# A change to a kernel

A Trainium2 kernel in raw Bass. Each change is traced through the code before it is run; then its result is given, and at the end why.

## The inputs

From the reference program:

~~~python
D_MODEL = 1024
BATCH = 1
SEQ = 512
DEPTH = 2
DEC_BATCH = 8
DEC_SEQ = 8
PAST_LEN = 4096
PAGE_SIZE = 128
ROPE_THETA = 500000.0
NORM_EPS = 1e-6
NEG_INF = -1e30
N_MLA_LAYERS = (DEPTH + 1) // 2
N_SWA_LAYERS = DEPTH // 2
MLA_HEADS = 16
MLA_Q_LORA = 384
MLA_KV_LORA = 256
MLA_NOPE = 64
MLA_ROPE = 32
MLA_V = 64
MLA_QBLK = 128
MLA_SCALE = (MLA_NOPE + MLA_ROPE) ** -0.5
SWA_HEADS = 16
SWA_KV_HEADS = 4
SWA_GROUP = SWA_HEADS // SWA_KV_HEADS
SWA_HEAD_DIM = D_MODEL // SWA_HEADS
SWA_ROT = SWA_HEAD_DIM // 4
SWA_SCALE = SWA_HEAD_DIM ** -0.5
WINDOW = 128
PEER_HEADS = 8
PEER_N_KEYS = 128
PEER_N_EXPERTS = PEER_N_KEYS * PEER_N_KEYS
PEER_TOPK = 16
PEER_KEY_DIM = 256
PEER_HALF = PEER_KEY_DIM // 2
PEER_BLOCK = 64
kernel_name = 'hybrid_mla_swa_peer_adaln_step'
~~~

The reference program's inputs, by name, type and shape:

~~~text
x_prompt: float32 [1, 512, 1024]
x_sample: float32 [8, 8, 1024]
cache_mla_ckv: float32 [1, 320, 128, 256]
cache_mla_kpe: float32 [1, 320, 128, 32]
cache_swa_k: float32 [1, 8, 128, 4, 64]
cache_swa_v: float32 [1, 8, 128, 4, 64]
page_table: int32 [8, 32]
c_prompt: float32 [1, 1024]
c_sample: float32 [8, 1024]
ln1_g: float32 [2, 1024]
ln2_g: float32 [2, 1024]
w_mod: float32 [2, 1024, 6144]
b_mod: float32 [2, 6144]
mla_w_in: float32 [1, 1024, 672]
mla_q_norm: float32 [1, 384]
mla_kv_norm: float32 [1, 256]
mla_w_uq: float32 [1, 384, 1536]
mla_w_uk: float32 [1, 256, 16, 64]
mla_w_uv: float32 [1, 256, 16, 64]
mla_w_o: float32 [1, 1024, 1024]
swa_w_qkv: float32 [1, 1024, 1536]
swa_b_qkv: float32 [1, 1536]
swa_sinks: float32 [1, 16]
swa_w_o: float32 [1, 1024, 1024]
peer_w_q: float32 [2, 1024, 2048]
peer_sub_keys: float32 [2, 8, 2, 128, 128]
peer_u: float32 [2, 16384, 1024]
peer_v: float32 [2, 16384, 1024]
final_g: float32 [1024]
~~~

## The kernel

This version passes the check below. Parts that the changes do not touch are left out, as marked.

~~~python
from contextlib import ExitStack, contextmanager
import numpy as np
import concourse.bass as bass
from concourse import mybir
ALU = mybir.AluOpType
ACT = mybir.ActivationFunctionType
F32 = mybir.dt.float32
I32 = mybir.dt.int32
U32 = mybir.dt.uint32
AX_X = mybir.AxisListType.X
P = 128
D = 1024
DC = D // P
SEQ = 512
NTP = SEQ // P
NT = NTP + 1
DB = 8
DS = 8
NS = DB * DS
# ... lines 20 to 24 left out
H = 16
QL, KL, NOPE, ROPE = 384, 256, 64, 32
QH = NOPE + ROPE
MLA_SCALE = float(QH) ** -0.5
HD = 64
KVH = 4
GRP = H // KVH
ROT = HD // 4
SWA_SCALE = float(HD) ** -0.5
SWA_N = (H + 2 * KVH) * HD
PH, NK, TOPK, HALF = 8, 128, 16, 128
HK = PH * TOPK
# ... lines 37 to 46 left out
class Chain:
    def __init__(self, eng, done):
        self.eng, self.done, self.base, self.n = eng, done, 0, 0
    def round(self, base):
        self.base, self.n = base, 0
    def step(self, ins):
        ins.then_inc(self.done, 1)
        self.n += 1
        self.eng.wait_ge(self.done, self.base + self.n)
# ... lines 56 to 58 left out
    def end(self, per):
        assert self.n == per, (self.n, per)
        self.eng.wait_ge(self.done, self.base + self.n)
def wait_apart(eng, sem, value, settled):
    if isinstance(value, int):
        eng.wait_ge(sem, value)
        return
    value = eng.to_reg(value)
    eng.wait_ge(*settled)
    eng.wait_ge(sem, value)
def build(nc, a, o):
    with ExitStack() as ctx:
        def sbuf(stack, name, shape, dt=F32, side="left"):
            return stack.enter_context(nc.sbuf_tensor(name, shape, dt, side=side))
        live = []
        def sem(name):
            live.append(nc.alloc_semaphore(name=name))
            return live[-1]
# ... lines 77 to 89 left out
        sb = lambda name, shape, dt=F32: sbuf(ctx, name, shape, dt)
        psum = ctx.enter_context(nc.psum_tensor("bank", [P, 8, 512], F32))
        bank = [psum[:, i, :] for i in range(8)]
        x = sb("x", [P, NT, D])
        ident = sb("ident", [P, P])
        mod = [sb("mod_prompt", [P, 3 * D]), None]
        stat = sb("stat", [P, 6])
        rstd = sb("rstd", [P, 4])
        junk = sb("junk", [P, D])
        def tiles(eng, body):
            with eng.Fori(0, NTP) as t:
                body(t, 0)
            body(NTP, 1)
        landed = [nc.alloc_semaphore(name=f"rows_in{i}") for i in range(RING)]
# ... lines 104 to 114 stand in the diff
        renew_semaphores()
        final_norm(nc, a, o, sbuf, sem, x, stat, rstd, junk, tiles)
@contextmanager
def sample_modulation(sbuf, mod, n):
    with ExitStack() as s:
        mod[1] = sbuf(s, f"mod_sample{n}", [P, 3 * D])
        yield
        mod[1] = None
def setup(nc, a, sbuf, sem, bank, x, ident, cT, stat):
    s = ExitStack()
    c9 = sbuf(s, "c9", [DB + 1, D])
    e9 = sbuf(s, "e9", [DB + 1, D])
    loaded, c_in = sem("su_loaded"), sem("su_c_in")
    e_done, silu_done, cT_ps, cT_done = sem("su_e"), sem("su_silu"), sem("su_cT_ps"), sem("su_cT")
    with nc.Block() as block:
# ... lines 130 to 139 left out
        def _(act):
# ... lines 141 to 143 left out
            nc.scalar.copy(cT[:], bank[0][:, 0:DC * (DB + 1)].rearrange("p (c n) -> p c n", c=DC)).then_inc(cT_done, 1)
        @block.vector
        def _(dve):
            ch = Chain(dve, silu_done)
            nc.vector.memset(stat[:, 3:4], EPS)
            nc.vector.memset(stat[:, 4:6], -0.5)
            dve.wait_ge(e_done, 1)
            ch.step(nc.vector.tensor_scalar(e9[:], e9[:], 1.0, None, ALU.add))
            ch.step(nc.vector.reciprocal(e9[:], e9[:]))
            ch.inc(nc.vector.tensor_tensor(c9[:], c9[:], e9[:], ALU.mult))
        @block.tensor
        def _(pe):
            pe.wait_ge(silu_done, 3)
            for c in range(DC):
                last = pe.transpose(bank[0][:, c * (DB + 1):(c + 1) * (DB + 1)], c9[:, c * P:(c + 1) * P],
                                    ident[0:DB + 1, 0:DB + 1])
            last.then_inc(cT_ps, 1)
# ... lines 161 to 168 stand in the diff
    gain = sbuf(s, "mr_gain", [P, ROUNDS, 512])
    rows = sbuf(s, "mr_rows", [P, ROUNDS, 512])
    w_in = [[sem(f"mr_w_in{k}{j}") for j in range(STRIPS)] for k in range(2)]
    vec_in, S_ps, S_row, S_gain, S_st = [sem("mr_" + n) for n in "vec_in row_ps row gained stored".split()]
    def chunk(q):
        ls, n = divmod(q, 6)
        return ls, n, ls // 2, ls % 2
    scaled = [q for q in range(STRIPS * ROUNDS) if q % 6 in (2, 3)]
    strip = lambda j: slice(32 * j, 32 * j + N)
    with nc.Block() as block:
        @block.sync
        def _(sp):
            def load(r):
                for j in range(STRIPS):
                    ls, n, layer, sub = chunk(r * STRIPS + j)
                    src = a["w_mod"][layer][:, sub * 3 * D + n * 512:sub * 3 * D + (n + 1) * 512]
                    sp.dma_start(w[r % 2][j][:], src.rearrange("(c p) n -> p c n", p=P)).then_inc(w_in[r % 2][j], 16)
            load(0)
            for q in range(STRIPS * ROUNDS):
                ls, n, layer, sub = chunk(q)
                r, j = divmod(q, STRIPS)
                src = a["b_mod"][layer:layer + 1, sub * 3 * D + n * 512:sub * 3 * D + (n + 1) * 512]
                sp.dma_start(bias[strip(j), r, :], src.to_broadcast([N, 512])).then_inc(vec_in, 16)
                if q in scaled:
# ... lines 193 to 201 stand in the diff
                for j in range(STRIPS):
                    pe.wait_ge(w_in[r % 2][j], 16 * (r // 2 + 1))
                if r >= 2:
                    pe.wait_ge(S_row, STRIPS * (r - 1))
                for c in range(DC):
                    for j in range(STRIPS):
                        last = pe.matmul(bank[STRIPS * (r % 2) + j][strip(j), :], cT[:, c, :], w[r % 2][j][:, c, :],
                                         start=(c == 0), stop=(c == DC - 1))
                last.then_inc(S_ps, 1)
        @block.vector
        def _(dve):
            dve.wait_ge(vec_in, 16 * (STRIPS * ROUNDS + len(scaled)))
            for r in range(ROUNDS):
                dve.wait_ge(S_ps, r + 1)
                for j in range(STRIPS):
                    nc.vector.tensor_tensor(rows[strip(j), r, :], bank[STRIPS * (r % 2) + j][strip(j), :], bias[strip(j), r, :],
                                            ALU.add).then_inc(S_row, 1)
                dve.wait_ge(S_row, STRIPS * (r + 1))
                for j in range(STRIPS):
                    if r * STRIPS + j in scaled:
                        nc.vector.scalar_tensor_tensor(out=rows[strip(j), r, :], in0=rows[strip(j), r, :], scalar=1.0,
                                                       in1=gain[strip(j), r, :], op0=ALU.add, op1=ALU.mult).then_inc(S_gain, 1)
        @block.scalar
        def _(act):
            for r in range(ROUNDS):
                act.wait_ge(S_row, STRIPS * (r + 1))
                if any(q < STRIPS * (r + 1) for q in scaled):
                    act.wait_ge(S_gain, sum(q < STRIPS * (r + 1) for q in scaled))
                for j in range(STRIPS):
                    ls, n, layer, sub = chunk(r * STRIPS + j)
                    act.dma_start(mod_rows[:, ls, n * 512:(n + 1) * 512], rows[strip(j), r, :]).then_inc(S_st, 16)
            act.wait_ge(S_st, 16 * STRIPS * ROUNDS)
    s.close()
def load_modulation(nc, sem, mod, mod_rows, ls, kinds=(0, 1)):
    S_in = sem(f"lm{ls}_in")
    with nc.Block() as block:
        @block.sync
        def _(sp):
            if 0 in kinds:
                sp.dma_start(mod[0][:], mod_rows[0:1, ls, :].to_broadcast([P, 3 * D])).then_inc(S_in, 16)
            if 1 in kinds:
                for half in range(2):
                    sp.dma_start(mod[1][half * NS:(half + 1) * NS, :],
                                 mod_rows[1:DB + 1, ls, :].unsqueeze(1).to_broadcast([DB, DS, 3 * D])).then_inc(S_in, 16)
            sp.wait_ge(S_in, 16 * ((0 in kinds) + 2 * (1 in kinds)))
def rms(nc, rstd, stat, cols, added, count):
    n = cols.stop - cols.start
    nc.gpsimd.tensor_tensor(rstd[:, cols], stat[:, cols], stat[:, 3:4].to_broadcast([P, n]), ALU.add).then_inc(added, 1)
    nc.gpsimd.wait_ge(added, count)
    return nc.gpsimd.tensor_tensor(rstd[:, cols], rstd[:, cols], stat[:, 4:4 + n], ALU.pow)
def squares_of_tiles(nc, x, junk, squares, done):
    for t in range(NT):
        if t:
            nc.scalar.wait_ge(done, t)
        nc.scalar.activation(junk[:], x[:, t, :], ACT.Square, scale=D ** -0.5, accum_out=squares[:, t:t + 1]).then_inc(done, 1)
def rms_of_tiles(nc, rms_inv, squares, stat, squared, added, done):
    nc.gpsimd.wait_ge(squared, NT)
    nc.gpsimd.tensor_tensor(rms_inv[:], squares[:], stat[:, 3:4].to_broadcast([P, NT]), ALU.add).then_inc(added, 1)
    nc.gpsimd.wait_ge(added, 1)
    nc.gpsimd.tensor_tensor(rms_inv[:], rms_inv[:], stat[:, 4:5].to_broadcast([P, NT]), ALU.pow).then_inc(done, 1)
def norm_steps(nc, ch, x, mod, rstd, h, t, kind):
# ... lines 263 to 269 stand in the diff
    qlT = sbuf(kept, "qlT", [P, 2, DB, P], side="right")
    qpT = sbuf(kept, "qpT", [P, DB, P], side="right")
    s = ExitStack()
    o_tok = sbuf(s, "o_tok", [P, NTP, D])
    with ExitStack() as s0:
        ckv = sbuf(s0, "ckv", [P, NT, KL])
        ckvT = sbuf(s0, "ckvT", [P, 2, NT * P])
        kpe = sbuf(s0, "kpe", [P, NT, ROPE])
        wuk = sbuf(s0, "wuk", [P, 2, H * NOPE])
        wuv = sbuf(s0, "wuv", [P, 2, H * HD])
        kT = sbuf(s0, "kT", [QH, NT * P])
        q = sbuf(s0, "q", [P, NT, H * QH])
# ... lines 282 to 288 stand in the diff
    return ckvS, ckvTS, kpeT, qlT, qpT
def mla_project(nc, a, o, sbuf, sem, bank, x, ident, mod, stat, rstd, junk, tiles, q, ckv, ckvT, kpe, kT, wuk, wuv):
    s = ExitStack()
    ZN = QL + KL + ROPE
    w_in = sbuf(s, "mp_w_in", [P, DC, ZN])
    w_uq = sbuf(s, "mp_w_uq", [P, QL // P, H * QH])
    qn = sbuf(s, "mp_qn", [P, QL])
    kvn = sbuf(s, "mp_kvn", [P, KL])
    cos = sbuf(s, "mp_cos", [P, NT, ROPE])
    sin = sbuf(s, "mp_sin", [P, NT, ROPE])
    h = sbuf(s, "mp_h", [P, D])
    squares = sbuf(s, "mp_squares", [P, NT])
    rms_inv = sbuf(s, "mp_rms_inv", [P, NT])
    hT = sbuf(s, "mp_hT", [P, DC, P])
# ... lines 303 to 308 left out
    names = "w_in vec_in x_ss h_ready hT_ps hT_ready z_ps z_ss latT_ps latT_ready q_ps q_copied dve_step stored later kept x_rms z_rms first added rms_step"
    (S_w, S_vec, S_xss, S_h, S_hTps, S_hT, S_zps, S_zss, S_latTps, S_latT, S_qps, S_qcp, S_dve,
     S_st, S_later, S_kept, S_xr, S_zr, S_1, S_add, S_x2) = [sem("mp_s_" + n) for n in names.split()]
    HB = ROPE // 2
    LAT_AT, PER = 2 + 4, 2 + 4 + 4
    with nc.Block() as block:
        @block.sync
        def _(sp):
            sp.dma_start(qn[:], a["mla_q_norm"][0:1, :].to_broadcast([P, QL])).then_inc(S_vec, 16)
            sp.dma_start(kvn[:], a["mla_kv_norm"][0:1, :].to_broadcast([P, KL])).then_inc(S_vec, 16)
# ... lines 319 to 322 left out
            sp.dma_start(wuk[:], a["mla_w_uk"][0].rearrange("(c p) h n -> p c (h n)", p=P)).then_inc(S_later, 16)
            sp.dma_start(wuv[:], a["mla_w_uv"][0].rearrange("(c p) h n -> p c (h n)", p=P)).then_inc(S_later, 16)
# ... lines 325 to 332 left out
        def _(pool):
            nc.gpsimd.memset(rstd[:], 0.0).then_inc(S_1, 1)
            rms_of_tiles(nc, rms_inv, squares, stat, S_xss, S_x2, S_xr)
            def body(t, kind):
                wait_apart(pool, S_zss, 2 * t + 2, (S_1, 1))
                rms(nc, rstd, stat, slice(1, 3), S_add, t + 1).then_inc(S_zr, 1)
# ... lines 339 to 341 left out
            tiles(pool, body)
        @block.scalar
        def _(act):
            squares_of_tiles(nc, x, junk, squares, S_xss)
            def body(t, kind):
# ... lines 347 to 351 left out
                nc.scalar.activation(junk[:, 0:QL], bank[2][:, 0:QL], ACT.Square, scale=QL ** -0.5,
                                     accum_out=stat[:, 1:2]).then_inc(S_zss, 1)
                nc.scalar.activation(junk[:, QL:QL + KL], bank[3][:, 0:KL], ACT.Square, scale=KL ** -0.5,
                                     accum_out=stat[:, 2:3]).then_inc(S_zss, 1)
                act.wait_ge(S_latTps, t + 1)
                nc.scalar.copy(cqT[:], bank[4][:, 0:QL].rearrange("p (c n) -> p c n", c=QL // P)).then_inc(S_latT, 1)
                nc.scalar.copy(ckvT[:, :, bass.ds(t * P, P)],
                               bank[5][:, 0:KL].rearrange("p (c n) -> p c n", c=2)).then_inc(S_latT, 1)
                nc.scalar.copy(kT[NOPE:QH, bass.ds(t * P, P)], bank[5][NOPE:QH, KL:KL + P]).then_inc(S_latT, 1)
# ... lines 361 to 363 left out
            tiles(act, body)
        @block.vector
        def _(dve):
# ... lines 367 to 370 left out
            def rotate(src, dst, c, sn, n):
                A, B = ta[:, 0:n, :], tb[:, 0:n, :]
                ch.inc(nc.vector.tensor_tensor(A, src, c.to_broadcast([P, n, ROPE]), ALU.mult))
                ch.inc(nc.vector.tensor_tensor(B[:, :, 0:HB], src[:, :, HB:ROPE], sn[:, :, 0:HB].to_broadcast([P, n, HB]), ALU.mult))
                ch.step(nc.vector.tensor_tensor(B[:, :, HB:ROPE], src[:, :, 0:HB], sn[:, :, HB:ROPE].to_broadcast([P, n, HB]), ALU.mult))
                ch.inc(nc.vector.tensor_tensor(dst, A, B, ALU.add))
            normed = Chain(dve, S_h)
            def norm(t, kind):
                normed.round(2 * t)
                norm_steps(nc, normed, x, mod, rms_inv[:, bass.ds(t, 1)], h, t, kind)
            def body(t, next_kind):
                ch.round(t * PER)
                dve.wait_ge(S_zr, t + 1)
                ch.inc(nc.vector.scalar_tensor_tensor(out=cq[:], in0=bank[2][:, 0:QL], scalar=rstd[:, 1:2], in1=qn[:],
                                                      op0=ALU.mult, op1=ALU.mult))
                dve.wait_ge(S_kept, t + START)
                ch.inc(nc.vector.scalar_tensor_tensor(out=ks[:], in0=bank[3][:, 0:KL], scalar=rstd[:, 2:3], in1=kvn[:],
                                                      op0=ALU.mult, op1=ALU.mult))
# ... lines 389 to 399 left out
            with dve.Fori(0, NTP - 1) as t:
# ... lines 401 to 404 left out
        def _(pe):
            pe.wait_ge(S_w, 32)
            def body(t, kind):
# ... lines 408 to 414 left out
                for c in range(DC):
                    pe.matmul(bank[2][:, 0:QL], hT[:, c, :], w_in[:, c, 0:QL], start=(c == 0), stop=(c == DC - 1))
                for c in range(DC):
                    last = pe.matmul(bank[3][:, 0:KL + ROPE], hT[:, c, :], w_in[:, c, QL:ZN],
                                     start=(c == 0), stop=(c == DC - 1))
# ... lines 420 to 432 left out
            tiles(pe, body)
    s.close()
def attend(nc, sbuf, sem, bank, s, tag, rounds, units, scale, prep, v_of, out_of, sink_of=None):
    U = len(units)
    KMAX = max(u["n"] for u in units)
    SB = 3
    sets = prep["sets"]
# ... lines 440 to 442 left out
    bias = sbuf(s, tag + "bias", [P, U])
# ... lines 444 to 449 left out
    names = "scores_ps bias_ready probs_ready probsT_ps probsT_ready out_ps out_free dve_step"
    S_sc, S_bias, S_pr, S_ptps, S_pt, S_ops, S_ofree, S_dve = [sem(tag + n) for n in names.split()]
    sink = sink_of is not None
    PER = sum(len(u["masks"]) + (4 if sink else 2) for u in units)
    def all_rounds(eng, name, body):
        if sets == 1:
            with eng.Fori(0, rounds) as i:
                prep[name](eng, i, 0)
                body(i, lambda u: None)
            return
        def run(i, last):
            def amid(u):
                if u == 1:
# ... lines 463 to 473 stand in the diff
                amid(u)
        all_rounds(pool, "pool", body)
    def pe_body(pe):
        def body(i, amid):
            def scores(u):
                un = units[u]
                if u % (U // sets) == 0:
                    prep["ready"](pe, sets * i + u // (U // sets))
                pe.matmul(score_bank(u)[:, 0:un["n"]], un["q"], un["k"], start=True, stop=True).then_inc(S_sc, 1)
            def values(u):
                keys = units[u]["keys"]
                wait_apart(pe, S_ofree, i * U + u + 1, prep["settled"])
                wait_apart(pe, S_pt, i * U + u + 1, prep["settled"])
# ... lines 487 to 492 left out
            for u, un in enumerate(units):
# ... lines 494 to 496 left out
                for j in range(un["n"] // P):
                    last = pe.transpose(turned_bank(u)[:, j * P:(j + 1) * P], probs[u % SB][:, j * P:(j + 1) * P], prep["ident"])
                last.then_inc(S_ptps, 1)
                if u:
                    values(u - 1)
                amid(u)
            values(U - 1)
        all_rounds(pe, "pe", body)
    def act_body(act):
        def body(i, amid):
            for u, un in enumerate(units):
                wait_apart(act, S_bias, i * U + u + 1, prep["settled"])
                if sink:
                    nc.scalar.activation(esink[:, u:u + 1], sink_of(i, u), ACT.Exp, bias=bias[:, u:u + 1])
                nc.scalar.activation(probs[u % SB][:, 0:un["n"]], score_bank(u)[:, 0:un["n"]], ACT.Exp,
                                     bias=bias[:, u:u + 1], scale=scale, accum_out=total[:, u:u + 1]).then_inc(S_pr, 1)
                amid(u)
        all_rounds(act, "act", body)
# ... lines 515 to 521 stand in the diff
                dve.wait_ge(S_sc, i * U + u + 1)
                for cols, mask in un["masks"]:
                    ch.step(nc.vector.tensor_tensor(b[:, cols], b[:, cols], mask, ALU.add))
                ch.step(nc.vector.tensor_reduce(top[:, u:u + 1], b[:, 0:un["n"]], AX_X, ALU.max))
                if sink:
                    ch.step(nc.vector.tensor_scalar(top[:, u:u + 1], top[:, u:u + 1], scale, sink_of(i, u), ALU.mult, ALU.max))
                nc.vector.tensor_scalar(bias[:, u:u + 1], top[:, u:u + 1], -1.0 if sink else -scale, None,
                                        ALU.mult).then_inc(S_bias, 1)
            def outputs(u):
                dve.wait_ge(S_ops, i * U + u + 1)
                if sink:
                    ch.step(nc.vector.tensor_tensor(total[:, u:u + 1], total[:, u:u + 1], esink[:, u:u + 1], ALU.add))
                ch.step(nc.vector.reciprocal(inv[:, u:u + 1], total[:, u:u + 1]))
                nc.vector.tensor_scalar(out_of(i, u), out_bank[:, 0:HD], inv[:, u:u + 1], None, ALU.mult).then_inc(S_ofree, 1)
            biases(0)
            biases(1)
            for u, un in enumerate(units):
                if u + 2 < U:
                    biases(u + 2)
                dve.wait_ge(S_ptps, i * U + u + 1)
# ... lines 542 to 551 stand in the diff
    wks = sbuf(s, "at_wks", [P, 2, NOPE])
    qT = [sbuf(s, f"at_qT{i}", [QH, SEQ]) for i in range(2)]
    kTs = [kT, sbuf(s, "at_kT1", [QH, SEQ])]
    causal = sbuf(s, "at_causal", [P, P])
    S_in, S_copied, S_qkps, S_qk, S_vps, S_v = [sem("at_" + n) for n in "mask_in copied qk_ps qk_ready v_ps v_ready".split()]
    S_kpe = sem("at_kpe_copied")
    def pool_prep(pool, h, odd):
        pool.wait_ge(S_qkps, h + START)
        nc.gpsimd.tensor_copy(qs[:], q[:, 0:NTP, bass.ds(h * QH, QH)])
        nc.gpsimd.tensor_copy(wks[:], wuk[:, :, bass.ds(h * NOPE, NOPE)]).then_inc(S_copied, 1)
    def pe_prep(pe, h, odd):
        pe.wait_ge(S_copied, h + 1)
        for t in range(NTP):
            pe.transpose(bank[0][0:QH, t * P:(t + 1) * P], qs[:, t, :], ident[:])
        for c in range(2):
            last = pe.matmul(bank[1][0:NOPE, :], wks[:, c, :], ckvT[:, c, 0:SEQ], start=(c == 0), stop=(c == 1))
        last.then_inc(S_qkps, 1)
    def act_prep(act, h, odd):
        act.wait_ge(S_qkps, h + 1 + START)
        nc.scalar.copy(qT[odd][:], bank[0][0:QH, :]).then_inc(S_qk, 1)
# ... lines 572 to 588 stand in the diff
            nc.gpsimd.tensor_copy(kTs[1][NOPE:QH, :], kT[NOPE:QH, 0:SEQ]).then_inc(S_kpe, 1)
            pool.wait_ge(S_kpe, 1)
            pool.sem_inc(S_qkps, START)
            pool_body(pool)
        @block.tensor
        def _(pe):
            for kt in range(NTP):
                for half in range(2):
                    for c in range(2):
                        last = pe.matmul(bank[2 * (kt % 4) + half][:], ckvT[:, c, kt * P:(kt + 1) * P],
                                         wuv[:, c, half * 512:(half + 1) * 512], start=(c == 0), stop=(c == 1))
                    last.then_inc(S_vps, 1)
            pe.wait_ge(S_v, 8)
            pe.wait_ge(S_kpe, 1)
# ... lines 603 to 610 left out
        def _(dve):
            dve.wait_ge(S_in, 16)
            dve_body(dve)
    s.close()
def mla_sample_queries(nc, sbuf, sem, bank, ident, q, kpe, ckv, ckvT, wuk, qlT, qpT, kpeT, ckvS, ckvTS):
    s = ExitStack()
# ... lines 617 to 620 left out
    S_cp, S_ps, S_w, S_ps2, S_rd, S_qlps = [sem("sq_" + n) for n in "copied w_ps w_ready q_ps q_ready ql_ps".split()]
    S_out = sem("sq_out")
    with nc.Block() as block:
        @block.gpsimd
        def _(pool):
# ... lines 626 to 629 left out
            nc.gpsimd.tensor_copy(ckvTS[:], ckvT[:, :, SEQ:SEQ + NS])
        @block.tensor
        def _(pe):
            for j in range(H // 2):
                for c in range(2):
                    n = 2 * j + c
                    last = pe.transpose(bank[n // 4][:, (n % 4) * P:(n % 4 + 1) * P], wuk[:, c, j * P:(j + 1) * P], ident[:])
            last.then_inc(S_ps, 1)
# ... lines 638 to 646 left out
            for h in range(H):
                r = slice((h % 2) * NOPE, (h % 2 + 1) * NOPE)
# ... lines 649 to 653 left out
        def _(act):
            act.wait_ge(S_ps, 1)
# ... lines 656 to 672 left out
def project_out(nc, w_o, tag, sbuf, sem, bank, x, ident, mod, junk, n_tiles, o_tok):
    s = ExitStack()
    w = sbuf(s, tag + "w", [P, DC, D])
    oT = sbuf(s, tag + "oT", [P, DC, n_tiles * P])
    S_tps, S_t, S_yps, S_scaled, S_added = [sem(tag + n) for n in "oT_ps oT_ready y_ps scaled added".split()]
# ... lines 678 to 680 left out
    with nc.Block() as block:
        @block.sync
        def _(sp):
            src = w_o.rearrange("(c p) n -> p c n", p=P)
            for n in range(2):
                sp.dma_start(w[:, :, n * 512:(n + 1) * 512], src[:, :, n * 512:(n + 1) * 512]).then_inc(w_in[n], 16)
# ... lines 687 to 715 left out
        def _(dve):
            for t in range(n_tiles):
                if t:
                    dve.wait_ge(S_added, t)
                for n in range(2):
                    dve.wait_ge(S_yps, 2 * t + n + 1)
                    nc.vector.tensor_tensor(junk[:, n * 512:(n + 1) * 512], product_bank(t, n)[:],
                                            mod[t // NTP][:, 2 * D + n * 512:2 * D + (n + 1) * 512], ALU.mult).then_inc(S_scaled, 1)
                dve.wait_ge(S_scaled, 2 * t + 2)
                nc.vector.tensor_tensor(x[:, t, :], x[:, t, :], junk[:], ALU.add).then_inc(S_added, 1)
    s.close()
def experts(nc, a, o, sbuf, sem, bank, x, ident, mod, mod_rows, stat, rstd, junk, landed, psum, latent, o_rows, latent_rows):
# ... lines 728 to 734 left out
    load_modulation(nc, sem, mod, mod_rows, 1, kinds=(0,))
    peer_keys(nc, a, sbuf, sem, bank, x, ident, mod, stat, rstd, junk, NTP, NTP, 0, h2, None, best, key, ranks)
    expert_rows(nc, a, o, sbuf, sem, bank, x, ident, mod, mod_rows, junk, stat, h2, best, key, ranks, landed, psum, latent, o_rows, latent_rows)
    s.close()
def rank_head(nc, ch, settled, halves, ranks, hd):
    def ranked(ins):
        ch.inc(ins)
        wait_apart(ch.eng, ch.done, ch.base + ch.n, settled)
# ... lines 743 to 753 left out
    wait_apart(ch.eng, ch.done, ch.base + ch.n, settled)
def peer_keys(nc, a, sbuf, sem, bank, x, ident, mod, stat, rstd, junk, n_tiles, n_first, layer, h2, hT, best, key, ranks):
# ... lines 756 to 771 left out
    S_xss, S_hTps, S_hT, S_n, S_qps, S_q, S_sps, S_s, S_dve, S_xr, S_add, S_twin = [sem(tag + n) for n in names.split()]
# ... lines 773 to 778 left out
    with nc.Block() as block:
# ... lines 780 to 790 left out
        def _(pool):
            pool.wait_ge(S_xss, n_tiles)
            nc.gpsimd.tensor_tensor(rms_inv[:], squares[:], stat[:, 3:4].to_broadcast([P, n_tiles]), ALU.add).then_inc(S_add, 1)
            pool.wait_ge(S_add, 1)
            nc.gpsimd.tensor_tensor(rms_inv[:], rms_inv[:], stat[:, 4:5].to_broadcast([P, n_tiles]), ALU.pow).then_inc(S_xr, 1)
# ... lines 796 to 882 left out
AT = [sum(SLOTS_OF[:n]) for n in range(len(TILES) + 1)]
# ... lines 884 to 918 left out
def expert_rows(nc, a, o, sbuf, sem, bank, x, ident, mod, mod_rows, junk, stat, h2, best, key, ranks, landed, psum, latent, o_rows, latent_rows):
# ... lines 920 to 942 left out
    (S_uf, S_vf, S_g, S_c, S_d, S_out, S_rank, S_in, S_sub, S_exp, S_gate, S_wide) = [sem("px_" + n) for n in names.split()]
# ... lines 944 to 950 left out
    ckv, ckvT, kpeT, qlT, qpT = latent
    KR = 4
    PC = NG + 1
# ... lines 954 to 962 left out
    bias = sbuf(s, "px_bias", [P, 2, PC])
# ... lines 964 to 969 left out
    (S_pages, S_mask, S_ktps, S_kt, S_sc, S_bias, S_pr, S_ptps, S_pt, S_pps, S_pd, S_kd) = [sem("px_" + n) for n in names.split()]
    names = "join_ready wgt_ready joined latent_stored"
    (S_join, S_wgt, S_fin, S_olst) = [sem("px_" + n) for n in names.split()]
    qk = room[:, 0:2560].rearrange("p (t n) -> p t n", t=2)
    v_rows = room[:, 2560:3584].rearrange("p (t n) -> p t n", t=NTP)
    kT = room[:, 3584:4608].rearrange("p (c n) -> p c n", c=2)
# ... lines 976 to 1001 left out
    (S_wu, S_m1, S_m2, S_c2, S_st, S_gp, S_kst, S_sel) = [sem("px_" + n) for n in names.split()]
    names = "squares root rms diag xT_ps hT_ready z_out roped qT_ps qT_ready a_scores a_bias a_probs a_pT_ps a_pT a_out sinkb esink normed oT_ps oT_ready x_ready h2_ready h2T_ps h2T_ready"
    (S_ss, S_root, S_rm, S_dg, S_xt, S_ht, S_ze, S_rope, S_qt, S_qe, S_as, S_ab, S_ap, S_at, S_ae, S_av, S_sb, S_es, S_on, S_ot, S_oe, S_xo, S_h2, S_h2t, S_h2e) = [
        sem("pd_" + n) for n in names.split()]
    names = "q_ready scores_ps scores_ready tops_done"
    (S_kqe, S_ks, S_kse, S_ktop) = [sem("pk_" + n) for n in names.split()]
# ... lines 1008 to 1026 left out
    (S_oli, S_sm, S_olps, S_olT, S_ops, S_otok, S_sot, S_soT, S_sm2, S_sm3, S_sm4, S_twin, S_z, S_sqt, S_sqe, S_skps, S_skt, S_ssc, S_sbi, S_spr, S_spt, S_spe, S_so, S_sor, S_oin, S_sc2, S_srope, S_new) = [
        sem("ps_" + n) for n in names.split()]
# ... lines 1029 to 1042 left out
        for at, stage, wide_n, layer in keys_users():
# ... lines 1044 to 1051 left out
    with nc.Block() as block:
        @block.sync
        def _(sp):
            sp.dma_start(iota[:], a["k_iota"]).then_inc(S_in, 16)
            sp.dma_start(pair[:], a["k_pair"]).then_inc(S_in, 16)
# ... lines 1057 to 1068 left out
            def load_item(n):
# ... lines 1070 to 1073 left out
                if kind != "wuv":
# ... lines 1075 to 1077 left out
                    src = table.rearrange("(c p) n -> p c n", p=P)[:, 2 * g:2 * g + 2, block_ * 512:(block_ + 1) * 512]
                    sp.dma_start(dst[:, 0:D].rearrange("p (c n) -> p c n", c=2), src).then_inc(done, 16)
                if kind == "qkv":
                    sp.dma_start(dst[:, D:D + P], bqkv[:, j * P:(j + 1) * P].to_broadcast([P, P])).then_inc(done, 16)
# ... lines 1082 to 1090 left out
            def sample_rows(dst, ls, at, done):
                for half in range(2):
                    sp.dma_start(dst[half * NS:(half + 1) * NS, :],
                                 mod_rows[1:DB + 1, ls, at:at + D].unsqueeze(1).to_broadcast([DB, DS, D])).then_inc(done, 16)
            sp.wait_ge(S_fin, DB)
            sp.dma_start(latent_rows, olat.rearrange("p b l -> p (b l)")).then_inc(S_olst, 16)
            with nc.allow_non_contiguous_dma(reason="two vectors of a thousand numbers"):
                sp.dma_start(shift1T[:], mod_rows[0, 2, 0:D].rearrange("(c p) -> p c", p=P)).then_inc(S_m1, 16)
                sp.dma_start(scale1T[:], mod_rows[0, 2, D:2 * D].rearrange("(c p) -> p c", p=P)).then_inc(S_m1, 16)
            sp.wait_ge(S_olst, 16)
            load_items(0, ("qkv",))
            for dst, src in ((band, a["k_band"]), (cos, a["k_cos16"]), (sin[:], a["k_sin16"]), (sinks[:], a["swa_sinks"][0:1, :].to_broadcast([P, H]))):
                sp.dma_start(dst, src).then_inc(S_c2, 16)
            for dst, ls, at in ((gate1, 2, 2 * D), (scale2, 3, D), (shift2, 3, 0)):
                sp.dma_start(dst, mod_rows[0:1, ls, at:at + D].to_broadcast([P, D])).then_inc(S_m2, 16)
            load_items(0, ("wo", "kw"))
            for name, src in (("swk_s", a["cache_swa_k"]), ("swv_s", a["cache_swa_v"])):
                sp.dma_start(o[name][0][:, 0:P - DS].rearrange("b t g d -> b (t g d)"),
                             src[0][:, DS:P].rearrange("b t g d -> b (t g d)")).then_inc(S_st, 16)
            load_items(1, ("qkv",))
            sp.wait_ge(S_out, 3 * 4)
            sp.dma_start(gate_p, mod_rows[0:1, 3, 2 * D:3 * D].to_broadcast([P, D])).then_inc(S_gp, 16)
# ... lines 1113 to 1135 left out
            sp.dma_start(snk, a["swa_sinks"].rearrange("a (h u) -> (a h) u", u=1).to_broadcast([H, DS]).rearrange("h (t u) -> h t u", u=1)).then_inc(S_sc2, 16)
            sp.wait_ge(S_srope, 1)
            sp.wait_ge(S_ze, 15)
            for b in range(DB):
                for name, rows in (("swk_s", s_qk[:, KC:KC + NKV]), ("swv_s", s_v)):
                    sp.dma_start(o[name][0, b, P - DS:P].rearrange("t g d -> t (g d)"), rows[b * DS:(b + 1) * DS, :]).then_inc(S_new, 16)
            sp.wait_ge(S_new, 16 * 2 * DB)
            sp.wait_ge(S_st, 32)
            def load_sequence(b):
                for dst, src in ((ka, o["swk_s"]), (va, o["swv_s"])):
                    sp.dma_start(dst[b % 2], src[0, b].rearrange("t g d -> t (g d)")).then_inc(skv_in[b % 2], 16)
                for dst, src in ((kb, a["cache_swa_k"]), (vb, a["cache_swa_v"])):
                    sp.dma_start(dst[b % 2][0:DS, :], src[0, b, 0:DS].rearrange("t g d -> t (g d)")).then_inc(skv_in[b % 2], 16)
# ... lines 1149 to 1163 left out
        def _(pool):
            def released(n):
                return (S_uf, u_slot[n] + 1) if n in u_slot else (S_vf, v_slot[n] + 1)
            def gather(table, slot, n):
# ... lines 1168 to 1171 left out
                at = x_of(t) * HK + slot - AT[t]
                pool.indirect_dma_start(row_buf[n % RING][:], None, table, offset(ap=experts[:, at:at + 1], axis=0)).then_inc(landed[n % RING], 16)
# ... lines 1174 to 1186 left out
        def _(dve):
            ch = Chain(dve, S_rank)
            kd = Chain(dve, S_kd)
            dve.wait_ge(S_in, 32)
# ... lines 1191 to 1222 left out
            def number(t):
                layer, xi = TILES[t]
                bt = bvt[:].rearrange("p (h k) -> p h k", h=PH)
                nc.vector.tensor_tensor(e[:, xi, :].rearrange("p (h k) -> p h k", h=PH), bt,
                                        bt[:, :, 0:1].to_broadcast([P, PH, TOPK]), ALU.subtract).then_inc(S_sub, 1)
                ch.step(nc.vector.scalar_tensor_tensor(out=num[:, 0, :], in0=num[:, 0, :], scalar=float(NK), in1=num[:, 1, :],
                                                       op0=ALU.mult, op1=ALU.add))
                at, base = xi * HK, float(layer * NK * NK)
# ... lines 1231 to 1236 left out
            def gate(t):
# ... lines 1238 to 1240 left out
                nc.vector.tensor_reduce(esum[:, :, 0], ev, AX_X, ALU.add).then_inc(S_gate, 1)
# ... lines 1242 to 1244 left out
                nc.vector.tensor_tensor(ev, ev, esum[:].to_broadcast([P, PH, TOPK]), ALU.mult).then_inc(S_gate, 1)
# ... lines 1246 to 1258 left out
            def add(t):
                layer, xi = TILES[t]
                rows = NS if xi == NTP else P
# ... lines 1262 to 1269 left out
                for n in range(2):
                    nc.vector.tensor_tensor(junk[0:rows, n * 512:(n + 1) * 512], bank[n][0:rows, :],
                                            g[0:rows, n * 512:(n + 1) * 512], ALU.mult).then_inc(S_out, 1)
                dve.wait_ge(S_out, 3 * t + 2)
                nc.vector.tensor_tensor(x[0:rows, xi, :], x[0:rows, xi, :], junk[0:rows, :], ALU.add).then_inc(S_out, 1)
            def latent_step(k):
                n, i = divmod(k, 4)
                b, g = divmod(n, PC)
                if i == 1 and n < PARTS:
                    cols = GP * P if g < NG else NS
                    src = bank[5][:, 0:cols]
# ... lines 1281 to 1286 left out
                    nc.vector.tensor_scalar(bias[:, b % 2, g:g + 1], ntop[:, b % 2, g:g + 1], MLA_SCALE, None, ALU.mult).then_inc(S_bias, 1)
                    if g == NG:
                        kd.step(nc.vector.tensor_reduce(one[:, b % 2, 1:2], ntop[:, b % 2, :], AX_X, ALU.min))
                        nc.vector.tensor_scalar(one[:, b % 2, 0:1], one[:, b % 2, 1:2], MLA_SCALE, None, ALU.mult).then_inc(S_join, 1)
# ... lines 1291 to 1298 left out
            def join(b):
# ... lines 1300 to 1309 left out
                nc.vector.tensor_tensor(olat[:, b:b + 1], part[:, 0:1], part[:, PC - 1:PC], ALU.add).then_inc(S_fin, 1)
            def rotate(rows, t, done):
# ... lines 1312 to 1319 left out
                nc.vector.tensor_tensor(v, ta, tb, ALU.add).then_inc(done, 1)
            def inverse(n, done):
# ... lines 1322 to 1327 left out
                nc.vector.tensor_tensor(rms, root, part_, ALU.mult).then_inc(S_rm, 1)
                dve.wait_ge(S_rm, done)
            def normed(t, col, done):
                kd.step(nc.vector.scalar_tensor_tensor(out=h2[:, t, :], in0=x[:, t, :], scalar=sq[:, 2 + col:3 + col], in1=scale2,
                                                       op0=ALU.mult, op1=ALU.mult))
                nc.vector.tensor_tensor(h2[:, t, :], h2[:, t, :], shift2, ALU.add).then_inc(S_h2, 1)
            def projected(t, half, src):
                cols = slice(half * 512, (half + 1) * 512)
                kd.step(nc.vector.tensor_tensor(h2[:, t, cols], src, gate1[:, cols], ALU.mult))
                nc.vector.tensor_tensor(x[:, t, cols], x[:, t, cols], h2[:, t, cols], ALU.add).then_inc(S_xo, 1)
            def pair_step(k, pr):
                if k == 1:
                    inverse(2, 2 * pr + 1)
                if k in (31, 32):
                    i = k - 31
                    if pr == 0 and i == 0:
                        dve.wait_ge(S_c2, 64)
                        nc.vector.tensor_scalar(nsinks[:], sinks[:], -1.0, None, ALU.mult).then_inc(S_sel, 1)
# ... lines 1346 to 1348 left out
                if off == 0 and 0 <= quad < 8:
# ... lines 1350 to 1355 left out
                    src = psum[:, 4:6, :].rearrange("p e (j n) -> p (e j) n", j=2)[:, :, 0:n]
# ... lines 1357 to 1363 left out
                    if q % 2:
                        dve.wait_ge(S_ab, 8 * pr + quad + 1)
                        nc.vector.tensor_tensor(a_sink[:, i, 8 * c:8 * c + 8], a_bias[:, i, 8 * c:8 * c + 8], sinks[:, 8 * c:8 * c + 8], ALU.add).then_inc(S_sb, 1)
                quad, off = divmod(k - 42, 3)
                if off == 0 and 0 <= quad < 8 and quad % 2:
# ... lines 1369 to 1375 left out
                    nc.vector.tensor_tensor(qk[:, i, c * 512:(c + 1) * 512].rearrange("p (h d) -> p h d", d=HD), bank[7].rearrange("p (h d) -> p h d", d=HD),
                                            a_total[:, i, cols].unsqueeze(2).to_broadcast([P, 8, HD]), ALU.mult).then_inc(S_on, 1)
# ... lines 1378 to 1421 left out
            def sample1_step(k):
# ... lines 1423 to 1432 left out
                if k == 35:
                    dve.wait_ge(S_z, 1)
                    dve.wait_ge(S_sqt, 1)
                    for c in range(2):
                        for half in range(2):
                            src = bank[4][half * HD:(half + 1) * HD, c * GRP * NS:(c + 1) * GRP * NS].rearrange("p (j b t) -> p b j t", j=GRP, b=DB)
                            nc.vector.tensor_copy(qbd[half * HD:(half + 1) * HD, :, c, 2 * c + half], src).then_inc(S_sqe, 1)
# ... lines 1440 to 1449 left out
                if off == 0 and 0 <= b < DB:
# ... lines 1451 to 1457 left out
                    for g in range(KVH):
                        rows = slice(g * GRP * DS, (g + 1) * GRP * DS)
# ... lines 1460 to 1491 left out
        def _(act):
# ... lines 1493 to 1548 left out
            def pair_step(k, pr):
# ... lines 1550 to 1559 left out
                if k in (4, 5):
# ... lines 1561 to 1564 left out
                    for c in range(DC):
                        last = nc.scalar.activation(hT[:, c, i * P:(i + 1) * P], bank[4 + 2 * i + c // 4][:, c % 4 * P:(c % 4 + 1) * P], ACT.Identity,
                                                    bias=shift1T[:, c:c + 1], scale=scale1T[:, c:c + 1])
                    last.then_inc(S_ht, 1)
                m, i = divmod(k - 14, 8)
                if 0 <= m < 3 and i < 2:
                    act.wait_ge(S_wu, multiplied(ITEM["qkv", 4 * m + 3, pr], i))
                    src = bank[4 + 2 * (m % 2) + i]
# ... lines 1573 to 1585 left out
                if off == 0 and 0 <= quad < 8:
# ... lines 1587 to 1592 left out
                    for half in range(2):
                        for j in range(2):
                            hd = 8 * c + GRP * half + j0 + j
                            last = nc.scalar.activation(a_probs[:, 2 * half + j, 0:n], bank[4 + half][:, j * 2 * P:j * 2 * P + n], ACT.Exp,
                                                        bias=a_bias[:, i, hd:hd + 1], scale=SWA_SCALE, accum_out=a_total[:, i, hd:hd + 1])
# ... lines 1598 to 1654 left out
            def sample0_step(k):
                if k == 1:
                    act.wait_ge(S_olps, 1)
                    for q in range(4):
                        src = bank[4 + q][:].rearrange("p (b c h t) -> p c h b t", b=2, c=2, h=H)
# ... lines 1660 to 1683 left out
            def sample1_step(k):
# ... lines 1685 to 1691 left out
                if off == 0 and 0 <= m < 3:
                    act.wait_ge(S_wu, multiplied(ITEM["qkv", 4 * m + 3, 3], 0))
                    src = bank[4 + m]
# ... lines 1695 to 1751 left out
        def _(pe):
# ... lines 1753 to 1822 left out
            def pair_step(k, pr):
# ... lines 1824 to 1855 left out
                if off == 0 and 0 <= quad < 8:
# ... lines 1857 to 1865 left out
                    for j in range(2):
                        for half in range(2):
                            rows = slice(half * HD, (half + 1) * HD)
# ... lines 1869 to 1916 left out
            def keys_step(now):
# ... lines 1918 to 1930 left out
                if found is not None:
# ... lines 1932 to 1938 left out
                    rows = {0: hT, 1: hT, 2: s_hT[0], 3: s_hT[1]}[stage]
# ... lines 1940 to 2052 left out
def final_norm(nc, a, o, sbuf, sem, x, stat, rstd, junk, tiles):
# ... lines 2054 to 2056 left out
    S_in, S_ss, S_r, S_dve, S_st, S_add = [sem("fn_" + n) for n in "gain_in x_ss x_rms dve_step stored added".split()]
# ... lines 2058 to 2132 left out
~~~

## The check

Each version is built for the chip and then run in the instruction-level simulator with its race detector on. The run must end, and the outputs must be finite and agree with the reference within bounds. A version can fail by a data race, a semaphore race, a deadlock, NaN or inf, wrong values, a read of memory that it has not written, or a refusal by the build. The simulator fills memory that was never written with NaN and refuses most reads of bytes that still belong to an earlier tile.

## Change 1, to the kernel above

~~~diff
--- before.py
+++ after.py
@@ -104,11 +104,11 @@
         o_rows = nc.dram_tensor("swa_rows", (DB, DS, H, HD), F32).ap()
         latent_rows = nc.dram_tensor("latent_rows", (P, DB * KL), F32).ap()
         mod_rows = nc.dram_tensor("mod_rows", (DB + 1, 4, 3 * D), F32).ap()
+        kept = ExitStack()
         with nc.sbuf_tensor("cT", [P, DC, DB + 1], F32) as cT:
             setup(nc, a, sbuf, sem, bank, x, ident, cT, stat)
             modulation_rows(nc, a, sbuf, sem, bank, cT, mod_rows)
-        kept = ExitStack()
-        latent = mla(nc, a, o, sbuf, sem, bank, x, ident, mod, mod_rows, stat, rstd, junk, tiles, kept)
+            latent = mla(nc, a, o, sbuf, sem, bank, x, ident, mod, mod_rows, stat, rstd, junk, tiles, kept, cT)
         renew_semaphores()
         experts(nc, a, o, sbuf, sem, bank, x, ident, mod, mod_rows, stat, rstd, junk, landed, psum, latent, o_rows, latent_rows)
         kept.close()
@@ -161,8 +161,8 @@
     s.close()
 def modulation_rows(nc, a, sbuf, sem, bank, cT, mod_rows):
     s = ExitStack()
-    STRIPS = 4
-    ROUNDS = 4 * 6 // STRIPS
+    STRIPS = 3
+    ROUNDS = 6 // STRIPS
     N = DB + 1
     w = [[sbuf(s, f"mr_w{k}{j}", [P, DC, 512]) for j in range(STRIPS)] for k in range(2)]
     bias = sbuf(s, "mr_bias", [P, ROUNDS, 512])
@@ -193,9 +193,6 @@
                     g = a["ln1_g" if sub == 0 else "ln2_g"][layer:layer + 1, (n - 2) * 512:(n - 1) * 512]
                     sp.dma_start(gain[strip(j), r, :], g.to_broadcast([N, 512])).then_inc(vec_in, 16)
             load(1)
-            for r in range(2, ROUNDS):
-                sp.wait_ge(S_ps, r - 1)
-                load(r)
         @block.tensor
         def _(pe):
             for r in range(ROUNDS):
@@ -263,7 +260,7 @@
     ch.step(nc.vector.scalar_tensor_tensor(out=h[:], in0=x[:, t, :], scalar=rstd[:, 0:1], in1=mod[kind][:, D:2 * D],
                                            op0=ALU.mult, op1=ALU.mult))
     ch.step(nc.vector.tensor_tensor(h[:], h[:], mod[kind][:, 0:D], ALU.add))
-def mla(nc, a, o, sbuf, sem, bank, x, ident, mod, mod_rows, stat, rstd, junk, tiles, kept):
+def mla(nc, a, o, sbuf, sem, bank, x, ident, mod, mod_rows, stat, rstd, junk, tiles, kept, cT):
     ckvS = sbuf(kept, "ckvS", [P, KL], side="right")
     ckvTS = sbuf(kept, "ckvTS", [P, 2, NS], side="right")
     kpeT = sbuf(kept, "kpeT", [ROPE, NS], side="right")
@@ -282,7 +279,7 @@
         with sample_modulation(sbuf, mod, 0):
             load_modulation(nc, sem, mod, mod_rows, 0)
             mla_project(nc, a, o, sbuf, sem, bank, x, ident, mod, stat, rstd, junk, tiles, q, ckv, ckvT, kpe, kT, wuk, wuv)
-        mla_prompt(nc, a, sbuf, sem, bank, ident, q, ckvT, kT, wuk, wuv, o_tok)
+        mla_prompt(nc, a, sbuf, sem, bank, ident, q, ckvT, kT, wuk, wuv, o_tok, cT, mod_rows)
         mla_sample_queries(nc, sbuf, sem, bank, ident, q, kpe, ckv, ckvT, wuk, qlT, qpT, kpeT, ckvS, ckvTS)
     project_out(nc, a["mla_w_o"][0], "mo_", sbuf, sem, bank, x, ident, mod, junk, NTP, o_tok)
     s.close()
@@ -463,11 +460,11 @@
                     prep[name](eng, 2 * i + 1, 1)
                 if u == U // 2 + 1 and not last:
                     prep[name](eng, 2 * i + 2, 0)
+                prep["beside"](name, i, u)
             body(i, amid)
         prep[name](eng, 0, 0)
-        with eng.Fori(0, rounds - 1) as i:
-            run(i, False)
-        run(rounds - 1, True)
+        for i in range(rounds):
+            run(i, i == rounds - 1)
     def pool_body(pool):
         def body(i, amid):
             for u in range(U):
@@ -515,7 +512,7 @@
     def dve_body(dve):
         ch = Chain(dve, S_dve)
         nc.vector.memset(inv[:], 0.0).then_inc(S_ofree, 1)
-        with dve.Fori(0, rounds) as i:
+        for i in range(rounds):
             ch.round(i * PER)
             def biases(u):
                 un, b = units[u], score_bank(u)
@@ -542,10 +539,11 @@
                 nc.vector.tensor_copy(probsT[u % 2][:, 0:un["n"]], turned_bank(u)[:, 0:un["n"]]).then_inc(S_pt, 1)
                 if u:
                     outputs(u - 1)
+                prep["beside"]("dve", i, u)
             outputs(U - 1)
             ch.end(PER)
     return pool_body, pe_body, act_body, dve_body
-def mla_prompt(nc, a, sbuf, sem, bank, ident, q, ckvT, kT, wuk, wuv, o_tok):
+def mla_prompt(nc, a, sbuf, sem, bank, ident, q, ckvT, kT, wuk, wuv, o_tok, cT, mod_rows):
     s = ExitStack()
     v = sbuf(s, "at_v", [P, NTP, H * HD])
     qs = sbuf(s, "at_qs", [P, NTP, QH])
@@ -572,17 +570,88 @@
         nc.scalar.copy(kTs[odd][0:NOPE, 0:SEQ], bank[1][0:NOPE, :]).then_inc(S_qk, 1)
     def ready(pe, h):
         wait_apart(pe, S_qk, 2 * h + 2, (S_in, 16))
+    STRIPS, COLS = 2, 512
+    per = 3 * D // COLS
+    ROUNDS = 3 * per // STRIPS
+    N = DB + 1
+    mw = [sbuf(s, f"md_w{j}", [P, DC, COLS]) for j in range(STRIPS)]
+    bias, gain, rows = [sbuf(s, "md_" + n, [P, 2, COLS]) for n in ("bias", "gain", "rows")]
+    strip = lambda j: slice(64 + 32 * j, 64 + 32 * j + N)
+    md_in = [sem(f"md_w_in{j}") for j in range(STRIPS)]
+    S_mvec, S_mps, S_mrow, S_mgain, S_mst = [sem("md_" + n) for n in "vec_in row_ps row gained stored".split()]
+    scaled = lambda r: r % 3 == 1
+    gained = lambda r: STRIPS * sum(1 for k in range(r) if scaled(k))
+    vectors = lambda r: 16 * sum(STRIPS * (2 if scaled(k) else 1) for k in range(r + 1))
+    PE_AT = {(r // 2 + 1, 3 + 4 * (r % 2)): r for r in range(ROUNDS)}
+    DVE_AT = {(r // 2 + 1 + r % 2, 5 - 4 * (r % 2)): r for r in range(ROUNDS)}
+    def modulation_products(r):
+        pe = nc.tensor
+        for j in range(STRIPS):
+            pe.wait_ge(md_in[j], 16 * (r + 1))
+        pe.wait_ge(S_mrow, STRIPS * r)
+        for c in range(DC):
+            for j in range(STRIPS):
+                last = pe.matmul(bank[1][strip(j), :], cT[:, c, :], mw[j][:, c, :], start=(c == 0), stop=(c == DC - 1))
+        last.then_inc(S_mps, 1)
+    def modulation_sums(r):
+        dve = nc.vector
+        dve.wait_ge(S_mps, r + 1)
+        dve.wait_ge(S_mvec, vectors(r))
+        if r >= 2:
+            dve.wait_ge(S_mst, 16 * STRIPS * (r - 1))
+        for j in range(STRIPS):
+            nc.vector.tensor_tensor(rows[strip(j), r % 2, :], bank[1][strip(j), :], bias[strip(j), r % 2, :], ALU.add).then_inc(S_mrow, 1)
+        if scaled(r):
+            dve.wait_ge(S_mrow, STRIPS * (r + 1))
+            for j in range(STRIPS):
+                nc.vector.scalar_tensor_tensor(out=rows[strip(j), r % 2, :], in0=rows[strip(j), r % 2, :], scalar=1.0,
+                                               in1=gain[strip(j), r % 2, :], op0=ALU.add, op1=ALU.mult).then_inc(S_mgain, 1)
+    def beside(name, i, u):
+        if name == "pe" and (i, u) in PE_AT:
+            modulation_products(PE_AT[i, u])
+        if name == "dve" and (i, u) in DVE_AT:
+            modulation_sums(DVE_AT[i, u])
     units = [dict(head=g, t=n, q=qT[g][:, n * P:(n + 1) * P], k=kTs[g][:, 0:(n + 1) * P], n=(n + 1) * P,
                   masks=[(slice(n * P, (n + 1) * P), causal[:])], keys=list(range(n + 1))) for g in range(2) for n in range(NTP)]
     pool_body, pe_body, act_body, dve_body = attend(
         nc, sbuf, sem, bank, s, "at_", H // 2, units, MLA_SCALE,
-        dict(pool=pool_prep, pe=pe_prep, act=act_prep, ready=ready, sets=2, ident=ident[:], settled=(S_in, 16)),
+        dict(pool=pool_prep, pe=pe_prep, act=act_prep, ready=ready, sets=2, ident=ident[:], settled=(S_in, 16), beside=beside),
         v_of=lambda i, u, kt: v[:, kt, bass.ds((2 * i + units[u]["head"]) * HD, HD)],
         out_of=lambda i, u: o_tok[:, units[u]["t"], bass.ds((2 * i + units[u]["head"]) * HD, HD)])
     with nc.Block() as block:
         @block.sync
         def _(sp):
             sp.dma_start(causal[:], a["k_causal"]).then_inc(S_in, 16)
+            def load(r):
+                for j in range(STRIPS):
+                    ls, n = divmod(STRIPS * r + j, per)
+                    ls, at = 1 + ls, (1 + ls) % 2 * 3 * D + n * COLS
+                    src = a["w_mod"][ls // 2][:, at:at + COLS]
+                    sp.dma_start(mw[j][:], src.rearrange("(c p) n -> p c n", p=P)).then_inc(md_in[j], 16)
+            def load_vectors(r):
+                for j in range(STRIPS):
+                    ls, n = divmod(STRIPS * r + j, per)
+                    ls, at = 1 + ls, (1 + ls) % 2 * 3 * D + n * COLS
+                    sp.dma_start(bias[strip(j), r % 2, :], a["b_mod"][ls // 2:ls // 2 + 1, at:at + COLS].to_broadcast([N, COLS])).then_inc(S_mvec, 16)
+                    if scaled(r):
+                        g = a["ln1_g" if ls % 2 == 0 else "ln2_g"][ls // 2:ls // 2 + 1, n * COLS - D:(n + 1) * COLS - D]
+                        sp.dma_start(gain[strip(j), r % 2, :], g.to_broadcast([N, COLS])).then_inc(S_mvec, 16)
+            load(0)
+            load_vectors(0)
+            load_vectors(1)
+            for r in range(ROUNDS):
+                if r + 1 < ROUNDS:
+                    sp.wait_ge(S_mps, r + 1)
+                    load(r + 1)
+                sp.wait_ge(S_mrow, STRIPS * (r + 1))
+                if scaled(r):
+                    sp.wait_ge(S_mgain, gained(r + 1))
+                for j in range(STRIPS):
+                    ls, n = divmod(STRIPS * r + j, per)
+                    sp.dma_start(mod_rows[:, 1 + ls, n * COLS:(n + 1) * COLS], rows[strip(j), r % 2, :]).then_inc(S_mst, 16)
+                if r + 2 < ROUNDS:
+                    load_vectors(r + 2)
+            sp.wait_ge(S_mst, 16 * STRIPS * ROUNDS)
             sp.wait_ge(S_in, 16)
         @block.gpsimd
         def _(pool):
~~~

### Trace

1. The hunks, in order.
 - `build`: `kept` opens before `cT`. `cT` [P,8,9] (288 bytes) now lives through `mla`.
 - `modulation_rows`: STRIPS=3, ROUNDS=6//3=2, so only layer-sub 0. The loop loading rounds 2 and up goes, with its `S_ps` wait.
 - `mla` passes `cT` and `mod_rows` to `mla_prompt`.
 - `attend`: `Fori` becomes a Python loop; `prep["beside"]` is called in `amid` and in the DVE loop.
 - `mla_prompt`: new `mw`, `bias`, `gain`, `rows`; semaphores `md_in[0..1]`, `S_mvec`, `S_mps`, `S_mrow`, `S_mgain`, `S_mst`; bank 1 at partitions 64 and 96; new SP loads and stores.

2. Does the shortened `modulation_rows` stay whole? q runs 0..5, so `chunk` gives ls=0, n=0..5. `scaled` is q=2,3. `vec_in` totals 16*(6+2)=128 and the DVE waits for 128. `load(0)` and `load(1)` fill separate `w[0]` and `w[1]`. The removed wait protected slot reuse, and no slot is reused with two rounds. Banks are 0..5. The columns written are those that `load_modulation(..., 0)` reads.

3. Are `mod_rows` layer-subs 1..3 written before their reads? per=6, ROUNDS=9, and STRIPS*r+j runs 0..17, so 1+ls covers 1..3 with n=0..5. The r%3==1 rounds hold n=2,3, and the gain column is n*512-1024 = 0 or 512. The SP ends with `sp.wait_ge(S_mst, 16 * STRIPS * ROUNDS)`, 288, inside the block; `experts` comes afterwards. Covered.

4. Space during `mla_prompt`, in bytes. Persistent: 20480+512+12288+24+16+4096 = 37416, plus `cT` 288 = 37704. Right side: 1024+512+256+8192+4096 = 14080, giving 51784. `o_tok` 16384 gives 68168. The `s0` tensors 5120+5120+640+8192+8192+2560+30720 = 60544 give 128712. `v`, `qs`, `wks`, `qT`, `at_kT1`, `causal`: 16384+1536+512+4096+2048+512 = 25088, giving 153800. Three `probs` and two `probsT` of 2048, if full width, give 164040. The new tensors: 2*16384+3*4096 = 45056, giving 209096. About 208 KiB is usable. The visible sum leaves about 3,700; some allocations are in omitted lines, so only the visible part is known to fit.

5. Bank 1. `pe_prep` writes `bank[1][0:NOPE, :]`, quadrants 0 and 1; `act_prep` reads the same. The products go to partitions 64..72 and 96..104, quadrants 2 and 3. The Trainium skill's PSUM page says that engines in different quadrants of one bank run clean, and that `first_mm` clears bits only over the quadrants written. The two strips interleave over c, yet sit in different quadrants, so neither start clears the other. The earlier `wuv` products used all of bank 1, and the PE passes `pe.wait_ge(S_v, 8)` first. Round r's overwrite waits `S_mrow` >= 2r, after both reads of round r-1. Ordered.

6. Operands. `rows`, `bias`, `gain` and the bank all start at partition 64 or 96 in each DVE instruction, so the quadrants agree, and only one input is PSUM. `scalar_tensor_tensor` on `rows` waits `S_mrow` >= 2(r+1) first. `cT` was written in `setup`. All legal.

7. Could the schedule deadlock? PE_AT puts r=0 at (1,3), r=1 at (1,7), r=2 at (2,3), r=8 at (5,3). DVE_AT puts r=0 at (1,5), r=1 at (2,1), r=8 at (5,5). PE r=1 needs `S_mrow` 2 from DVE (1,5), which needs `S_mps` 1 from PE (1,3). PE r=2 at (2,3) needs DVE (2,1). Each wait names an earlier position. The SP issues `load(r+1)` after `S_mps` r+1, before waiting for the sums. No cycle appears in the printed lines; PE lines 494 to 496 are left out.

8. `mw` reuse: `md_in[j]` gets one increment of 16 per round, and the next load is issued only after `S_mps` >= r+1, so after PE consumed the previous one. Single in flight per semaphore; sound.

9. Now `S_mvec`. The SP issues `load_vectors(0)` and `load_vectors(1)` back to back, with no wait between. Round 0 is two DMAs (32). Round 1 is scaled, four DMAs (64). All six raise the one semaphore. The DVE at r=0 executes `dve.wait_ge(S_mvec, vectors(0))`, 32. Can other increments meet it? The skill's DMA page says completion is not FIFO per issuing engine, and that two DMAs in flight on one semaphore let the later one's early engine increments fill the earlier one's count. So 32 can consist partly of round 1's increments while a round 0 `bias` row is still landing.

10. Does anything else order the round 0 bias before that read? `S_mps` >= 1 needs `md_in` >= 16, raised by other DMAs; the SP has no wait on `S_mvec` anywhere. `md_in` >= 16 proves nothing for round 0's `bias`, whose loads are issued after `load(0)`. The suspicion stands, on every schedule the wait is ambiguous.

11. Middle trip, r=2: `vectors(2)`=16*(2+4+2)=128. Its DMAs are issued in SP iteration 0 after `S_mrow` 2, and those of round 3 in iteration 1 after `S_mrow` 4. Sums 2 may wait while round 3's are in flight, so the same fault recurs. By the last trip, r=8, nothing follows and 384 is the full total, which is unambiguous.

12. `S_mst` has the same shape. At r=2 the DVE waits 32, meant for round 0's two stores. Sums 1 already raised `S_mrow` to 4, so the SP may have issued round 1's stores with no wait on round 0's. Increments of round 1 can meet the wait in place of round 0's. Contrast the old `w_in[r % 2][j]`, one semaphore per slot, and `vec_in`, awaited only in total.

13. Unrolling: with integer i, `wait_apart` takes its first branch and `bass.ds` gets integers; `Chain.round(i * PER)` keeps the count. Nothing breaks.

14. Ranking: the `S_mvec` wait at attention round 1 comes first, then `S_mst`. Both are waits that unordered DMA increments can satisfy, and a data race on `bias` is what can follow from the first. Values would likely be right in a benign order. The forecast is that the detector reports a semaphore race; the remaining doubt is whether the simulator treats one queue's DMAs as ordered.

Verdict before the run: it fails with a semaphore race (chance of passing: 17 in 100).

### Result

The version failed with a semaphore race.

~~~text
SemaphoreRace: DVE (I-2057) waits for semaphore $164 md_vec_in >= 32, which can be met by SP (I-652) (incremented it to 16), SP (I-653) (incremented it to 32) and also by SP (I-656) (incremented it to 80), SP (I-657) (incremented it to 96): on hardware the wait may pass after either.
~~~

## Trying a fix

Step 9 found it: I-652 and I-653 are round 0's two `bias` loads, raising `md_vec_in` to 32; I-656 and I-657 belong to round 1. Step 12 names the same slip in `S_mst`. Each `r % 2` slot needs its own semaphore for loads and another for stores.

~~~diff
--- before.py
+++ after.py
@@ -579,8 +579,9 @@
     strip = lambda j: slice(64 + 32 * j, 64 + 32 * j + N)
     md_in = [sem(f"md_w_in{j}") for j in range(STRIPS)]
-    S_mvec, S_mps, S_mrow, S_mgain, S_mst = [sem("md_" + n) for n in "vec_in row_ps row gained stored".split()]
+    S_mps, S_mrow, S_mgain = [sem("md_" + n) for n in "row_ps row gained".split()]
+    S_mvec, S_mst = [[sem(f"md_{n}{k}") for k in range(2)] for n in ("vec_in", "stored")]
     scaled = lambda r: r % 3 == 1
     gained = lambda r: STRIPS * sum(1 for k in range(r) if scaled(k))
-    vectors = lambda r: 16 * sum(STRIPS * (2 if scaled(k) else 1) for k in range(r + 1))
+    vectors = lambda r: 16 * sum(STRIPS * (2 if scaled(k) else 1) for k in range(r % 2, r + 1, 2))
     PE_AT = {(r // 2 + 1, 3 + 4 * (r % 2)): r for r in range(ROUNDS)}
     DVE_AT = {(r // 2 + 1 + r % 2, 5 - 4 * (r % 2)): r for r in range(ROUNDS)}
@@ -597,7 +598,7 @@
         dve = nc.vector
         dve.wait_ge(S_mps, r + 1)
-        dve.wait_ge(S_mvec, vectors(r))
+        dve.wait_ge(S_mvec[r % 2], vectors(r))
         if r >= 2:
-            dve.wait_ge(S_mst, 16 * STRIPS * (r - 1))
+            dve.wait_ge(S_mst[r % 2], 16 * STRIPS * (r // 2))
         for j in range(STRIPS):
             nc.vector.tensor_tensor(rows[strip(j), r % 2, :], bank[1][strip(j), :], bias[strip(j), r % 2, :], ALU.add).then_inc(S_mrow, 1)
@@ -633,8 +634,8 @@
                     ls, n = divmod(STRIPS * r + j, per)
                     ls, at = 1 + ls, (1 + ls) % 2 * 3 * D + n * COLS
-                    sp.dma_start(bias[strip(j), r % 2, :], a["b_mod"][ls // 2:ls // 2 + 1, at:at + COLS].to_broadcast([N, COLS])).then_inc(S_mvec, 16)
+                    sp.dma_start(bias[strip(j), r % 2, :], a["b_mod"][ls // 2:ls // 2 + 1, at:at + COLS].to_broadcast([N, COLS])).then_inc(S_mvec[r % 2], 16)
                     if scaled(r):
                         g = a["ln1_g" if ls % 2 == 0 else "ln2_g"][ls // 2:ls // 2 + 1, n * COLS - D:(n + 1) * COLS - D]
-                        sp.dma_start(gain[strip(j), r % 2, :], g.to_broadcast([N, COLS])).then_inc(S_mvec, 16)
+                        sp.dma_start(gain[strip(j), r % 2, :], g.to_broadcast([N, COLS])).then_inc(S_mvec[r % 2], 16)
             load(0)
             load_vectors(0)
@@ -649,8 +650,9 @@
                 for j in range(STRIPS):
                     ls, n = divmod(STRIPS * r + j, per)
-                    sp.dma_start(mod_rows[:, 1 + ls, n * COLS:(n + 1) * COLS], rows[strip(j), r % 2, :]).then_inc(S_mst, 16)
+                    sp.dma_start(mod_rows[:, 1 + ls, n * COLS:(n + 1) * COLS], rows[strip(j), r % 2, :]).then_inc(S_mst[r % 2], 16)
                 if r + 2 < ROUNDS:
                     load_vectors(r + 2)
-            sp.wait_ge(S_mst, 16 * STRIPS * ROUNDS)
+            for k in range(2):
+                sp.wait_ge(S_mst[k], 16 * STRIPS * len(range(k, ROUNDS, 2)))
             sp.wait_ge(S_in, 16)
         @block.gpsimd
~~~

Round r+2's loads and stores follow `S_mrow` of round r or later, hence the DVE's earlier waits on that slot, so no uncounted increment can meet them. The final store waits are 160 and 128 for five even and four odd rounds. Two more semaphores are needed, and no SBUF. The remaining risk is a second fault in omitted lines, such as bank use or PE order; passing is likely. Chance of passing: 83 in 100.

The patched version passed the check.

The run confirms that the patched version passes; it was not run on a chip. The patch cures the fault: each slot's count is met only by the DMAs it counts, and both slots may still be in flight together. No part of the change is given up. A semaphore for each slot is not the only cure: by the same rule the sync engine could wait for one slot's full count before it issues the next slot's DMAs, which no run tried. No run tested the `S_mst` split alone, so the run does not prove that hunk needed.

## Why change 1 failed

The rule comes from the DMA page of the Trainium skill: completion is not FIFO per issuing engine, and two DMAs in flight on one semaphore can pass a wait early, seen on trn2 as stale reads. So on a chip the sum could read a stale `bias`. Before the change, `bias` and `rows` held a place for every round, and the counts of their loads and stores, `vec_in` and `S_st`, were awaited only as full totals.

The trace in hindsight. The forecast before the run was right, by the right cause. Steps 9 and 10 decided it.

Step 4 rested on left-out allocations and step 7 on left-out PE lines; the patched version keeps both unchanged and passes, so space and deadlock are settled for the simulator. Step 12's `S_mst` fault is not named by the message; the patched version splits that semaphore too.

To carry over. When several DMAs raise one semaphore, check whether an intermediate count on it is awaited while DMAs that the wait does not count may already be in flight. Those are safe only if they are ordered after the wait or after the increments it counts; otherwise order them so, or give each slot its own semaphore.
